# A change to a kernel

A Trainium2 kernel in Tile. Each change is traced through the code before it is run; then its result is given, and at the end why.

## The inputs

From the reference program:

~~~python
D_MODEL = 1024
BATCH = 1
SEQ = 256
DEPTH = 2
GRID_W = 64
CTX_LEN = 256
POOL_WIDTH = D_MODEL // 4
POOL_WINDOWS = (2, 4, 8, 16)
POOL_GROUPS = len(POOL_WINDOWS)
POOL_GROUP_DIM = POOL_WIDTH // POOL_GROUPS
HYENA_WIDTH = D_MODEL // 4
HYENA_SHORT = 3
HYENA_BANDS = 16
HYENA_EMB = 1 + 2 * HYENA_BANDS
HYENA_FILTER_HIDDEN = 64
HYENA_TARGET = 1e-2
HYENA_FAST_DECAY_PCT = 0.3
HYENA_SLOW_DECAY_PCT = 1.5
DIFF_HEADS = 4
DIFF_WIDTH = D_MODEL // 2
DIFF_V_DIM = DIFF_WIDTH // DIFF_HEADS
DIFF_HEAD_DIM = DIFF_V_DIM // 2
DIFF_QK_WIDTH = DIFF_HEADS * 2 * DIFF_HEAD_DIM
ROPE_FREQS = DIFF_HEAD_DIM // 4
ROPE_THETA = 10000.0
Q_BLOCK = 128
MIX_WIDTH = POOL_WIDTH + HYENA_WIDTH + DIFF_WIDTH
HYENA_OFF = POOL_WIDTH
ATT_OFF = POOL_WIDTH + 3 * HYENA_WIDTH
IN_WIDTH = ATT_OFF + 2 * DIFF_QK_WIDTH + DIFF_WIDTH
D_FF = ((8 * D_MODEL // 3 + 127) // 128) * 128
N_EXPERTS = 8
TOP_K = 2
D_FF_EXPERT = 7 * D_MODEL // 2
N_DENSE = (DEPTH + 1) // 2
N_MOE = DEPTH // 2
~~~

The reference program's inputs, by name, type and shape:

~~~text
x: float32 [1, 256, 1024]
c: float32 [1, 1024]
ctx: float32 [1, 256, 1024]
c_ctx: float32 [1024]
mod_w: float32 [2, 1024, 6144]
mod_b: float32 [2, 6144]
norm1_g: float32 [2, 1024]
norm2_g: float32 [2, 1024]
w_in: float32 [2, 1024, 2560]
w_out: float32 [2, 1024, 1024]
pool_lin: float32 [2, 4, 64, 64]
pool_scale: float32 [2, 256]
hy_short_w: float32 [2, 3, 768]
hy_short_b: float32 [2, 768]
hy_f_w1: float32 [2, 33, 64]
hy_f_b1: float32 [2, 64]
hy_f_freq1: float32 [2, 64]
hy_f_w2: float32 [2, 64, 64]
hy_f_b2: float32 [2, 64]
hy_f_freq2: float32 [2, 64]
hy_f_w3: float32 [2, 64, 512]
hy_bias: float32 [2, 256]
qk_norm_g: float32 [2, 2, 64]
diff_lambda: float32 [2, 4, 64]
subln_g: float32 [2, 128]
ffn_w_gate: float32 [1, 1024, 2816]
ffn_w_up: float32 [1, 1024, 2816]
ffn_w_down: float32 [1, 2816, 1024]
router_w: float32 [1, 1024, 8]
moe_w_gate: float32 [1, 8, 1024, 3584]
moe_w_up: float32 [1, 8, 1024, 3584]
moe_w_down: float32 [1, 8, 3584, 1024]
~~~

## The kernel

This version passes the check below. Parts that the changes do not touch are left out, as marked.

~~~python
import math
from contextlib import ExitStack
import numpy as np
import concourse.bacc as bacc
import concourse.bass as bass
import concourse.tile as tile
from concourse import mybir
from concourse.bass_utils import run_bass_kernel_spmd
F32 = mybir.dt.float32
F32R = mybir.dt.float32r
I32 = mybir.dt.int32
AF = mybir.ActivationFunctionType
OP = mybir.AluOpType
AX = mybir.AxisListType
P = 128
D = 1024
KD = D // P
L = 256
T = 2 * L
HID = 64
NF = 22
FE = 3584
NFT = FE // 512
NE = 8
# ... lines 25 to 30 stand in the diff
    def add(self, name, a):
        a = np.asarray(a, np.float32)
        a = a.reshape(a.shape[0], -1)
# ... lines 34 to 39 left out
        return np.ascontiguousarray(np.concatenate(self.parts, axis=1))
def shape_tables():
# ... lines 42 to 52 left out
    c.add("ct", fold(np.cos(phi)))
    c.add("st", fold(np.sin(phi)))
    c.add("ift_c", fold(np.cos(phi).T))
    c.add("ift_s", fold(np.sin(phi).T))
# ... lines 57 to 64 stand in the diff
    cs, sn = np.zeros((64, L)), np.zeros((64, L))
    for d in range(64):
        ang = (pos[d // 32] * inv_freq[d % 16]).astype(f32).astype(np.float64)
# ... lines 68 to 75 left out
    for g, win in enumerate((2, 4, 8, 16)):
# ... lines 77 to 79 left out
    sel = np.zeros((P, 2))
# ... lines 81 to 127 left out
def lay_out(i):
    tabs, par = shape_tables(), parameter_columns(i)
# ... lines 130 to 142 left out
    down = np.asarray(i["ffn_w_down"][0])
# ... lines 144 to 149 left out
    a["ed"] = np.ascontiguousarray(w.transpose(0, 1, 2, 4, 3, 5).reshape(NE, NFT, 2, P, 2048))
    return a, tabs.at, par.at
class Trunk:
    def __init__(self, nc, tc, ap, out, tab_at, par_at, dump=None):
        self.nc, self.tc, self.ap, self.out = nc, tc, ap, out
# ... lines 155 to 171 stand in the diff
        self.nc.sync.dma_start(t, self.ap["tabs"][:rows, lo:hi])
        return t
    def par(self, name):
        lo, hi = self.par_at[name]
        return self.pars[:, lo:hi]
    def tmp(self, tag, bufs=2, w=T, dt=F32):
        return self.temps.tile([P, T], dt, name=self.name(tag), tag=tag, bufs=bufs)[:, :w]
    def block(self, tag, w=T, dt=F32):
        return self.blocks.tile([P, T], dt, name=self.name(tag), tag=tag, bufs=1)[:, :w]
    def weight(self, src, n=1024):
        nc = self.nc
        raw = self.ring.tile([P, 1024], F32, name=self.name("raw"), tag="raw", bufs=6)[:, :n]
        nc.sync.dma_start(raw, src)
        hi = self.ring.tile([P, 1024], F32R, name=self.name("wh"), tag="wh", bufs=3)[:, :n]
        lo = self.ring.tile([P, 1024], F32R, name=self.name("wl"), tag="wl", bufs=3)[:, :n]
        nc.scalar.copy(hi, raw)
        nc.vector.tensor_sub(lo, raw, hi.bitcast(F32))
        return hi, lo
    def split(self, src, hi, lo):
        self.nc.scalar.copy(hi, src)
        self.nc.vector.tensor_sub(lo, src, hi.bitcast(F32))
    def three(self, ps, w, x, start, stop):
        mm = self.nc.tensor.matmul
        mm(ps, w[0], x[0], start=start, stop=False)
        mm(ps, w[0], x[1], start=False, stop=False)
        mm(ps, w[1], x[0], start=False, stop=stop)
# ... lines 198 to 201 left out
        nc.vector.tensor_scalar(v, ms, scale, EPS, op0=OP.mult, op1=OP.add)
        nc.scalar.activation(y, v, AF.Ln)
        nc.scalar.activation(y, y, AF.Exp, scale=-0.5)
# ... lines 205 to 208 left out
    def exp_tables(self):
        self.tc.keep_in_program_order(self.nc.scalar.preload_act_table_set("natural_log_exp_and_others"))
    def load(self, es):
        nc, tc = self.nc, self.tc
        pool = lambda name, **k: es.enter_context(tc.tile_pool(name=name, bufs=1, **k))
        self.keep = pool("keep")
        self.psum = pool("psum", space=bass.MemoryType.PSUM)
# ... lines 216 to 234 stand in the diff
        both = self.pars[:, lo:lo + 2 * KD]
        sc = self.keep.tile([P, 2 * KD], F32, name="silu_c")
        nc.scalar.activation(sc, both, AF.Exp, scale=-1.0)
        nc.vector.tensor_scalar(sc, sc, 1.0, None, op0=OP.add)
        nc.vector.reciprocal(sc, sc)
        nc.vector.tensor_mul(sc, sc, both)
        self.cvec = self.pre.tile([P, KD, 32], F32, name="cvec")
        nc.gpsimd.memset(self.cvec, 0.0)
        for j in range(2):
            nc.vector.tensor_copy(self.cvec[:, :, j], sc[:, j * KD:(j + 1) * KD])
# ... lines 245 to 254 stand in the diff
                    nc.tensor.matmul(ps[g:g + 32], self.cvec[:, k], w[:, kk], start=k < 4, stop=k >= 4,
# ... lines 256 to 262 stand in the diff
            nc.vector.tensor_add(self.modT[l][:, 4 * ct:4 * ct + 4], p2.rearrange("p (b s) -> p b s", s=2),
                                 mb.unsqueeze(2).to_broadcast([P, 4, 2]))
    def sine(self, dst, a):
# ... lines 266 to 272 left out
        c3 = 2.0 * math.pi - c1 - c2
        nc.vector.scalar_tensor_tensor(r, n, -c1, a, op0=OP.mult, op1=OP.add)
        nc.vector.scalar_tensor_tensor(r, n, -c2, r, op0=OP.mult, op1=OP.add)
# ... lines 276 to 294 stand in the diff
            nc.tensor.matmul(ps, w, src, start=True, stop=True)
            a = self.tmp("t2", w=L)
# ... lines 297 to 312 stand in the diff
                for b in range(2):
                    c = slice(2 * t + b, 2 * t + b + 1)
                    for d in range(2):
                        nc.tensor.matmul(tot[:, c], ha[:, d * L + b * P:d * L + (b + 1) * P], self.ones[:, 0:1],
                                         start=d == 0, stop=d == 1)
            part = self.pre.tile([P, 4], F32, name=f"ksum{l}")
            nc.vector.tensor_scalar(part, tot, float(L), None, op0=OP.mult)
            nc.vector.tensor_add(self.ksc[:, l], part[:, 0:2], part[:, 2:4])
# ... lines 321 to 327 stand in the diff
                    nc.scalar.copy(self.kf[l][:, f, j], ps)
    def lambdas(self):
        nc = self.nc
        lv = self.par("dlam")[:64].rearrange("p (l j) -> p l j", l=2)
        pr = self.pre.tile([64, 2, 2], F32, name="lamp")
        nc.vector.tensor_mul(pr, lv[:, :, 0::2], lv[:, :, 1::2])
        ps = self.aux(4)
        nc.tensor.matmul(ps, self.ones[:64], pr.rearrange("p l j -> p (l j)"), start=True, stop=True)
        e = self.pre.tile([P, 4], F32, name="lame")
        nc.scalar.activation(e, ps, AF.Exp)
        self.nlam = self.pre.tile([P, 2], F32, name="nlam")
        for l in range(2):
            init = 0.8 - 0.6 * math.exp(-0.3 * l)
            nc.vector.tensor_sub(self.nlam[:, l:l + 1], e[:, 2 * l + 1:2 * l + 2], e[:, 2 * l:2 * l + 1])
            nc.vector.tensor_scalar(self.nlam[:, l:l + 1], self.nlam[:, l:l + 1], -init, None, op0=OP.add)
# ... lines 343 to 359 left out
        ps = self.aux(w)
# ... lines 361 to 364 left out
    def normed(self, l, which, w=T):
        nc = self.nc
        r, a, b = self.norm(l, which, w)
# ... lines 368 to 387 stand in the diff
        sq = self.tmp("t1", w=w)
        nc.scalar.activation(sq, ps, AF.Square)
        z = self.block(f"{'qk'[j]}{h}", w)
        nc.scalar.copy(z, ps)
        ms = self.aux(w)
        nc.tensor.matmul(ms, self.bones, sq, start=True, stop=True)
        sw = self.aux(L)
        nc.tensor.matmul(sw, self.permg[j], z[:, :L], start=True, stop=True)
        r = self.rstd(ms, 1.0 / 64.0)
        a, b = self.tmp("t2", w=L), self.tmp("t1", w=L)
        nc.vector.tensor_mul(b, sw, self.rope_s)
        nc.vector.tensor_mul(a, z[:, :L], self.gcos[j])
        nc.vector.tensor_add(a, a, b)
        nc.vector.tensor_mul(z[:, :L], a, r[:, :L])
        if w > L:
            nc.vector.scalar_tensor_tensor(z[:, L:], z[:, L:], self.par(f"qkg{l}{j}"), r[:, L:], op0=OP.mult, op1=OP.mult)
        return z
    def attend(self, l, h, qt, q, k, v, o):
# ... lines 406 to 421 stand in the diff
        nc.vector.tensor_scalar(e[:, 1, :nk], e[:, 1, :nk], st[:, 6:7], None, op0=OP.mult)
        nc.vector.scalar_tensor_tensor(e[:, 0, :nk], e[:, 0, :nk], st[:, 4:5], e[:, 1, :nk], op0=OP.mult, op1=OP.add)
        pt = self.aux(nk)
        for b in range(nk // P):
# ... lines 426 to 434 left out
    def head_out(self, l, h, o, w):
        nc = self.nc
        sq = self.tmp("t1", w=w)
        nc.scalar.activation(sq, o, AF.Square)
        ms = self.aux(w)
        nc.tensor.matmul(ms, self.ones, sq, start=True, stop=True)
        r = self.rstd(ms, 1.0 / P)
        t = self.tmp("t2", w=w)
        nc.vector.scalar_tensor_tensor(t, o, self.subg, r, op0=OP.mult, op1=OP.mult)
        hi, lo = self.block(f"q{h}", w, F32R), self.block(f"k{h}", w, F32R)
        self.split(t, hi, lo)
        return hi, lo
    def short_conv(self, l, j, ps, w):
# ... lines 448 to 450 left out
        nc.scalar.activation(y, ps, AF.Identity, bias=self.par(f"sb{l}")[:, j:j + 1], scale=sw[:, 6 + j:7 + j])
        y3, p3 = (a.rearrange("p (s t) -> p s t", t=L) for a in (y, ps))
        nc.vector.scalar_tensor_tensor(y3[:, :, 1:], p3[:, :, :L - 1], sw[:, j:j + 1], y3[:, :, 1:], op0=OP.mult, op1=OP.add)
        nc.vector.scalar_tensor_tensor(y3[:, :, :L - 1], p3[:, :, 1:], sw[:, 12 + j:13 + j], y3[:, :, :L - 1], op0=OP.mult, op1=OP.add)
        return y
# ... lines 456 to 462 stand in the diff
        for t in range(2):
            ps = self.aux(w)
            for s in range(ns):
                for b in range(2):
# ... lines 467 to 473 stand in the diff
            for ps, tabl in ((uc, self.ct), (us, self.st)):
                for t in range(2):
                    nc.tensor.matmul(ps, tabl[:, t, fs], ut[:, t, :w], start=t == 0, stop=t == 1)
            kc, ks = (self.kf[l][:, f, j].unsqueeze(1).to_broadcast([P, ns, L]) for j in range(2))
            y = self.temps.tile([P, 2, T], F32, name=self.name("yf"), tag="e", bufs=2)
            tt = self.tmp("t1", w=w)
            v3 = lambda a: a.rearrange("p (s c) -> p s c", c=L)
# ... lines 481 to 487 left out
            for b in range(2):
                for s in range(ns):
                    c = s * L + b * P
# ... lines 491 to 502 stand in the diff
        return out
    def pool_block(self, l, b, ps, w):
        nc = self.nc
        ns, W = w // L, L + 2 * PAD
        v3 = lambda a: a.rearrange("p (s t) -> p s t", t=L)
        wide = lambda tag: self.temps.tile([P, 2, W], F32, name=self.name(tag), tag=tag, bufs=1)[:, :ns]
# ... lines 509 to 513 left out
        add = nc.gpsimd.tensor_add
# ... lines 515 to 530 left out
        po = self.aux(w)
        nc.tensor.matmul(po, self.par(f"lin{l}")[:, b * P:(b + 1) * P], d, start=True, stop=True)
        t = self.tmp("t2", w=w)
        nc.vector.tensor_scalar(t, po, self.par(f"pscale{l}")[:, b:b + 1], None, op0=OP.mult)
# ... lines 535 to 541 stand in the diff
        for j in range(2):
            g = self.par(f"qkg{l}{j}")
# ... lines 544 to 553 stand in the diff
                ts = slice(t * P, (t + 1) * P)
                for kk in range(2):
                    kb = 2 * c + kk
                    f = slice(kk * 512, (kk + 1) * 512)
                    xh, xl = xm[kb]
                    first, last = kb == 0, kb == KD - 1
# ... lines 560 to 563 left out
        for t in range(4):
            vt = self.block(f"v{t}")
            nc.scalar.copy(vt, pv[t])
            v.append(vt)
        self.dump(f"k{l}", k)
        self.dump(f"q{l}", q)
# ... lines 570 to 585 stand in the diff
        nc = self.nc
        x = self.x[k]
        for s in range(w // L):
            c = slice(s * L, (s + 1) * L)
            nc.vector.scalar_tensor_tensor(x[:, c], ps[:, c], gate[:, k, s:s + 1], x[:, c], op0=OP.mult, op1=OP.add)
    def merge(self, l, ym, w):
        order = [4, 5, 6, 7, 0, 1, 2, 3]
        gate = self.modT[l][:, 16:24]
        for d in range(KD):
            wh, wl = self.weight(self.ap[f"wout{l}"][d])
            ps = self.mm(w)
            for n, k in enumerate(order):
                c = slice(k * P, (k + 1) * P)
# ... lines 599 to 629 stand in the diff
        rw = self.par("router").rearrange("p (k e) -> p k e", k=KD)
        for t in range(2):
            for k in range(KD):
                nc.tensor.matmul(ps[:, t], xf[k][:, t * P:(t + 1) * P], rw[:, k], start=k == 0, stop=k == KD - 1)
# ... lines 634 to 661 left out
        M, G, t2 = small("routed"), small("comb"), small("comb2")
# ... lines 663 to 692 left out
    def selection(self, e, base, dst):
        for t in range(2):
            self.nc.vector.tensor_scalar(dst[:, t], self.iota[:, base:base + P], self.rank[:, t, e:e + 1],
                                         self.M[:, t, e:e + 1], op0=OP.is_equal, op1=OP.mult)
    def gather(self, pair, base=0):
        nc, mp = self.nc, self.moe
# ... lines 699 to 705 stand in the diff
                for j in range(2):
# ... lines 707 to 718 stand in the diff
        nc.scalar.copy(hi, raw)
        nc.vector.tensor_sub(lo, raw, hi.bitcast(F32))
        return hi, lo
    def slot_gate(self, e, sel):
        nc, mp = self.nc, self.moe
        ps = self.aux(L + 2)
        for t in range(2):
            nc.tensor.transpose(ps[:, t * P:(t + 1) * P], sel[:, t].bitcast(F32), self.ident)
        back = mp.tile([P, L], F32R, name=self.name("back"), tag="back", bufs=2)
        nc.scalar.copy(back, ps[:, :L])
        pg = self.aux(2)[:, 0:1]
        for t in range(2):
            nc.tensor.matmul(pg, sel[:, t].bitcast(F32), self.G[:, t, e:e + 1], start=t == 0, stop=t == 1)
        g = mp.tile([P, 1], F32, name=self.name("sg"), tag="sg", bufs=2)
        nc.vector.tensor_copy(g, pg)
        return g, back
    def hidden(self, pg, pu, dt):
        nc, mp = self.nc, self.moe
        h = mp.tile([P, 512], F32, name=self.name("h"), tag="h", bufs=2)
        nc.scalar.activation(h, pg, AF.Silu)
        nc.vector.tensor_mul(h, h, pu)
        pt = self.aux()
        for j in range(4):
            nc.tensor.transpose(pt[:, j * P:(j + 1) * P], h[:, j * P:(j + 1) * P], self.ident)
        return pt
    def scatter(self, ye, back, gate):
        nc = self.nc
        for d in range(0, KD, 2):
            ps = self.aux()
            for j in range(2):
                c = slice((d + j) * P, (d + j + 1) * P)
                for i in range(2):
                    nc.tensor.matmul(ps[:, j * L:(j + 1) * L], ye[i][:, c], back, start=i == 0, stop=i == 1)
            for j in range(2):
                x = self.x[d + j][:, :L]
# ... lines 754 to 803 stand in the diff
        for pair in range(NE // 2):
            sel, xg = self.gather(pair, base=P)
# ... lines 806 to 835 stand in the diff
                self.expert_out(pd, sg, back)
    def store(self):
        for k in range(KD):
            self.nc.sync.dma_start(self.out[:, k], self.x[k][:, :L])
    def run(self, upto=99):
        nc, tc = self.nc, self.tc
        with ExitStack() as es:
            self.load(es)
# ... lines 844 to 855 stand in the diff
                self.perm, self.bones = self.table(self.pre, "perm"), self.table(self.pre, "bones")
                self.icnt = self.table(self.pre, "icnt").rearrange("p (b t) -> p b t", b=2)
# ... lines 858 to 885 stand in the diff
                xf = []
                for k in range(KD):
                    t = self.x[k][:, L:]
                    nc.vector.tensor_mul(t, self.x[k][:, :L], r)
                    nc.scalar.activation(t, t, AF.Identity, bias=b[:, k, 0:1], scale=a[:, k, 0:1])
# ... lines 891 to 898 stand in the diff
            self.experts()
            self.store()
# ... lines 901 to 904 left out
def build(arrays, tab_at, par_at, upto=99, dumps=None):
# ... lines 906 to 908 left out
    def dump(name, tiles):
        if dumps is not None and name in dumps:
            w = tiles[0].shape[-1]
            o = nc.dram_tensor(f"dump_{name}", (P, len(tiles), w), F32, kind="ExternalOutput").ap()
            for i, t in enumerate(tiles):
                nc.sync.dma_start(o[:, i], t)
# ... lines 915 to 918 left out
def kernel(**inputs):
    inputs = {k: np.asarray(v) for k, v in inputs.items()}
    arrays, tab_at, par_at = lay_out(inputs)
# ... lines 922 to 925 left out
~~~

## The check

Each version is built for the chip and then run in the instruction-level simulator with its race detector on. The run must end, and the outputs must be finite and agree with the reference within bounds. A version can fail by a data race, a semaphore race, a deadlock, NaN or inf, wrong values, a read of memory that it has not written, or a refusal by the build. The simulator fills memory that was never written with NaN and refuses most reads of bytes that still belong to an earlier tile. Tile gives a tile its slot at its first write; tiles of one tag take their slots in the order in which the code first writes them, while other ready work may be reordered; a deadlock over slots is found when the kernel is built. The race detector takes semaphore waits and drains, with what follows from them, as order. Queue order serves between TensorE's matmuls and transposes, except in the row-tile case below; on another engine it does not order a compute instruction's write after an earlier compute instruction's read, whatever the distance. It also counts as data races, when nothing orders them, two engines on one PSUM bank and 32-partition quadrant, reads included; two matmuls from different row tiles of one tiling mode into one bank and quadrant; and two Pool instructions in which different Q7 cores both read or both write the same 16 partitions, the cores being counted from each operand's start partition. A wait on an engine's compute instruction covers its earlier compute instructions. Most reads of SBUF or PSUM bytes last written under another tensor's name are refused, padding included.

## Change 1, to the kernel above

~~~diff
--- before.py
+++ after.py
@@ -25,6 +25,7 @@
 EPS = 1e-6
 MAGIC = 1.5 * 2.0 ** 23
 PAD = 8
+MMB, AUX, RAW = 3, 2, 10
 class Columns:
     def __init__(self):
         self.at, self.parts, self.n = {}, [], 0
@@ -57,8 +58,6 @@
     lo, hi = math.log(100.0) / 1.5, math.log(100.0) / 0.3
     deltas = np.linspace(lo, hi, 256).astype(f32)[None]
     dec = np.exp((-tt * deltas).astype(f32).astype(np.float64))
-    dec = np.stack([dec, dec], axis=1)
-    dec[0, 1] = 0.0
     c.add("decay", fold(dec))
     inv_freq = np.power(10000.0, -np.arange(16) / 16.0).astype(f32)
     pos = np.stack([t // 64, t % 64]).astype(f32)
@@ -155,17 +154,19 @@
         self.tab_at, self.par_at = tab_at, par_at
         self.dump = dump or (lambda name, t: None)
         self.n = 0
+        self.pending, self.turn = [], 0
     def name(self, s):
         self.n += 1
         return f"{s}_{self.n}"
     def mm(self, w=T):
-        t = self.psum.tile([P, 512], F32, name=self.name("mm"), tag="mm", bufs=3)
+        t = self.psum.tile([P, 512], F32, name=self.name("mm"), tag="mm", bufs=MMB)
         return t[:, :w]
     def aux(self, w=512):
-        t = self.psum.tile([P, 512], F32, name=self.name("aux"), tag="aux", bufs=3)
+        t = self.psum.tile([P, 512], F32, name=self.name("aux"), tag="aux", bufs=AUX)
         return t[:, :w]
-    def wide(self):
-        return self.psum.tile([P, 1024], F32, name=self.name("wide"), tag="wide", bufs=1)
+    def sc(self, w=512):
+        t = self.psum.tile([P, 512], F32, name=self.name("sc"), tag="sc", bufs=8 - AUX - MMB)
+        return t[:, :w]
     def table(self, pool, name, rows=P):
         lo, hi = self.tab_at[name]
         t = pool.tile([rows, hi - lo], F32, name=f"tab_{name}")
@@ -216,19 +217,19 @@
         n = self.ap["par"].shape[1]
         self.pars = self.keep.tile([P, n], F32, name="pars")
         nc.sync.dma_start(self.pars, self.ap["par"])
-        self.x = []
-        for k in range(KD):
-            t = self.keep.tile([P, T], F32, name=f"x{k}")
-            nc.sync.dma_start(t, self.ap["x"][:, k])
-            self.x.append(t)
+        self.x = [self.keep.tile([P, T], F32, name=f"x{k}") for k in range(KD)]
         self.ident = self.table(self.keep, "ident")
         self.ones = self.table(self.keep, "ones")
         self.sel = self.table(self.keep, "sel")
         self.modT = [self.keep.tile([P, 48, 2], F32, name=f"modT{l}") for l in range(2)]
         nc.scalar.preload_act_table_set("natural_log_exp_and_others")
+    def load_x(self):
+        for k in range(KD):
+            self.nc.sync.dma_start(self.x[k], self.ap["x"][:, k])
     def load_pre(self, es):
         pool = lambda name: es.enter_context(self.tc.tile_pool(name=name, bufs=1))
-        self.pre, self.ring, self.blocks, self.temps = pool("pre"), pool("ring"), pool("blocks"), pool("temps")
+        self.normp, self.ring, self.blocks = pool("normp"), pool("ring"), pool("blocks")
+        self.pre, self.temps = pool("pre"), pool("temps")
     def conditioning(self):
         nc = self.nc
         lo = self.par_at["c"][0]
@@ -245,10 +246,16 @@
     def modulation(self, l, parts):
         nc = self.nc
         for ct in [2 * j + h for j in parts for h in range(2)]:
-            ps = self.aux()
+            self.modulation_columns(l, ct)
+    def modulation_columns(self, l, ct, tags=("modw",), psum=None):
+            nc = self.nc
+            psum = psum or self.aux
+            ps = psum()
             for q in range(4):
-                w = self.ring.tile([P, 2, 512], F32, name=self.name("modw"), tag="modw", bufs=2)
-                nc.sync.dma_start(w, self.ap[f"mod{l}"][ct * 4 + q].rearrange("p (k f) -> p k f", k=2))
+                w = self.ring.tile([P, 1024], F32, name=self.name("modw"), tag=tags[q % len(tags)],
+                                   bufs=2 if tags[q % len(tags)] == "modw" else 6)
+                nc.sync.dma_start(w, self.ap[f"mod{l}"][ct * 4 + q])
+                w = w.rearrange("p (k f) -> p k f", k=2)
                 for kk in range(2):
                     k = 2 * q + kk
                     g = 32 * (k % 4)
@@ -256,7 +263,7 @@
                                      tile_position=(0, g))
             row = self.tmp("t1")
             nc.scalar.copy(row, ps)
-            p2 = self.aux(8)
+            p2 = psum(8)
             for b in range(4):
                 nc.tensor.matmul(p2[:, 2 * b:2 * b + 2], row[:, b * P:(b + 1) * P], self.sel, start=True, stop=True)
             mb = self.par(f"mod_b{l}")[:, 4 * ct:4 * ct + 4]
@@ -276,19 +283,11 @@
         nc.vector.scalar_tensor_tensor(r, n, -c3, r, op0=OP.mult, op1=OP.add)
         nc.vector.tensor_scalar(r, r, 3.1415925, -3.1415925, op0=OP.min, op1=OP.max)
         nc.scalar.activation(dst, r, AF.Sin)
-    def filters(self):
-        nc = self.nc
-        self.ct = self.table(self.pre, "ct").rearrange("p (a f) -> p a f", a=2)
-        self.st = self.table(self.pre, "st").rearrange("p (a f) -> p a f", a=2)
-        self.kf = [self.pre.tile([P, 2, 2, L], F32, name=f"kf{l}") for l in range(2)]
-        self.ksc = self.pre.tile([P, 2, 2], F32, name="ksc")
+    def filter_net(self):
+        nc = self.nc
         feat = self.block("v0", L)
         lo, hi = self.tab_at["feat"]
         nc.sync.dma_start(feat[:33], self.ap["tabs"][:33, lo:hi])
-        decay = [self.block(f"v{1 + t}") for t in range(2)]
-        lo, hi = self.tab_at["decay"]
-        for t in range(2):
-            nc.sync.dma_start(decay[t], self.ap["tabs"][:, lo + t * 512:lo + (t + 1) * 512])
         src = feat[:33]
         for j, w in ((1, self.par("w1")[:33]), (2, self.par("w2"))):
             ps = self.aux(L)
@@ -297,16 +296,30 @@
             nc.vector.tensor_scalar(a, ps, self.par(f"hy_f_b{j}"), self.par(f"hy_f_freq{j}"), op0=OP.add, op1=OP.mult)
             src = self.block(f"q{j}", L)
             self.sine(src, a)
+        return src
+    def filter_tables(self):
+        self.decay = self.block("v1")
+        lo, hi = self.tab_at["decay"]
+        self.nc.sync.dma_start(self.decay, self.ap["tabs"][:, lo:hi])
+        self.ct = self.table(self.pre, "ct").rearrange("p (a f) -> p a f", a=2)
+        self.st = self.table(self.pre, "st").rearrange("p (a f) -> p a f", a=2)
+    def filters(self, src):
+        nc, decay = self.nc, self.decay
+        self.kf = [self.pre.tile([P, 2, 2, L], F32, name=f"kf{l}") for l in range(2)]
+        self.ksc = self.pre.tile([P, 2, 2], F32, name="ksc")
         w3 = self.par("w3")
         for l in range(2):
             hs = [self.block(f"k{2 * l + t}") for t in range(2)]
-            tot = self.aux(4)
+            tot = self.sc(4)
             for t in range(2):
-                ps = self.aux()
+                ps = self.sc()
                 nc.tensor.matmul(ps, src[64 * l:64 * l + 64, t * P:(t + 1) * P], w3[64 * l:64 * l + 64],
                                  start=True, stop=True)
                 hd, ha = self.tmp("t1"), self.tmp("t2")
-                nc.vector.tensor_mul(hd, ps, decay[t])
+                v3 = lambda a: a.rearrange("p (d c) -> p d c", d=2)
+                nc.vector.tensor_mul(v3(hd), v3(ps), decay[:, t * L:(t + 1) * L].unsqueeze(1).to_broadcast([P, 2, L]))
+                if t == 0:
+                    nc.vector.memset(hd[0:1, L:], 0.0)
                 nc.scalar.activation(ha, hd, AF.Abs)
                 nc.vector.tensor_add(hs[t][:, :L], hd[:, :L], hd[:, L:])
                 nc.vector.tensor_sub(hs[t][:, L:], hd[:, :L], hd[:, L:])
@@ -321,7 +334,7 @@
             nc.vector.reciprocal(self.ksc[:, l], self.ksc[:, l])
             for f in range(2):
                 for j, tabl in enumerate((self.ct, self.st)):
-                    ps = self.aux(L)
+                    ps = self.sc(L)
                     for t in range(2):
                         nc.tensor.matmul(ps, tabl[:, t, f * P:(f + 1) * P], hs[t][:, j * L:(j + 1) * L],
                                          start=t == 0, stop=t == 1)
@@ -368,20 +381,27 @@
         xm = []
         for k in range(KD):
             t = self.tmp("t2", w=w)
-            nc.vector.tensor_mul(t, self.x[k][:, :w], r)
-            nc.scalar.activation(t[:, :L], t[:, :L], AF.Identity, bias=b[:, k, 0:1], scale=a[:, k, 0:1])
-            if w > L:
-                nc.vector.tensor_scalar(t[:, L:], t[:, L:], a[:, k, 1:2], b[:, k, 1:2], op0=OP.mult, op1=OP.add)
-            hi, lo = self.block(f"xh{k}", w, F32R), self.block(f"xl{k}", w, F32R)
-            self.split(t, hi, lo)
+            hi, lo = (self.normp.tile([P, T], F32R, name=self.name(n), tag=f"{n}{k}")[:, :w] for n in ("xh", "xl"))
+            for j in range(w // L):
+                c = slice(j * L, (j + 1) * L)
+                aj, bj = a[:, k, j:j + 1], b[:, k, j:j + 1]
+                nc.vector.scalar_tensor_tensor(t[:, c], self.x[k][:, c], aj, r[:, c], op0=OP.mult, op1=OP.mult)
+                nc.scalar.activation(hi[:, c], t[:, c], AF.Identity, bias=bj)
+                nc.vector.scalar_tensor_tensor(lo[:, c], t[:, c], bj, hi[:, c].bitcast(F32), op0=OP.add, op1=OP.subtract)
             xm.append((hi, lo))
         return xm
-    def project(self, src, xm, w, k_outer=False):
-        wh, wl = self.weight(src)
-        ps = self.mm(w)
+    def project(self, src, xm, w):
+        return self.projects([src], xm, w)[0]
+    def projects(self, srcs, xm, w):
+        self.turn += len(srcs)
+        if self.pending and self.turn % 2:
+            self.modulation_columns(*self.pending.pop(0))
+        ws = [s if isinstance(s, tuple) else self.weight(s) for s in srcs]
+        ps = [self.mm(w) for _ in srcs]
         for k in range(KD):
             c = slice(k * P, (k + 1) * P)
-            self.three(ps, (wh[:, c], wl[:, c]), (xm[k][0][:, :w], xm[k][1][:, :w]), k == 0, k == KD - 1)
+            for p, (wh, wl) in zip(ps, ws):
+                self.three(p, (wh[:, c], wl[:, c]), (xm[k][0][:, :w], xm[k][1][:, :w]), k == 0, k == KD - 1)
         return ps
     def qk_block(self, l, j, h, ps, w):
         nc = self.nc
@@ -406,16 +426,16 @@
         nc = self.nc
         qs = slice(qt * P, (qt + 1) * P)
         k0, nk = (0, T) if qt < 2 else (L, L)
-        s = self.wide().rearrange("p (m k) -> p m k", m=2)
+        s = [self.sc(nk) for _ in range(2)]
         for m in range(2):
             r = slice(64 * m, 64 * m + 64)
-            nc.tensor.matmul(s[:, m, :nk], q[h][r, qs], k[h][r, k0:k0 + nk], start=True, stop=True)
+            nc.tensor.matmul(s[m], q[h][r, qs], k[h][r, k0:k0 + nk], start=True, stop=True)
         st = self.temps.tile([P, 8], F32, name=self.name("st"), tag="st", bufs=4)
-        nc.vector.tensor_reduce(st[:, 0:2], s[:, :, :nk], axis=AX.X, op=OP.max, negate=True)
-        nc.vector.tensor_scalar(st[:, 0:2], st[:, 0:2], 0.125, None, op0=OP.mult)
         e = self.temps.tile([P, 2, T], F32, name=self.name("e"), tag="e", bufs=2)
         for m in range(2):
-            nc.scalar.activation(e[:, m, :nk], s[:, m, :nk], AF.Exp, bias=st[:, m:m + 1], scale=0.125,
+            nc.vector.tensor_reduce(st[:, m:m + 1], s[m], axis=AX.X, op=OP.max, negate=True)
+            nc.vector.tensor_scalar(st[:, m:m + 1], st[:, m:m + 1], 0.125, None, op0=OP.mult)
+            nc.scalar.activation(e[:, m, :nk], s[m], AF.Exp, bias=st[:, m:m + 1], scale=0.125,
                                  accum_out=st[:, 2 + m:3 + m])
         nc.vector.reciprocal(st[:, 4:6], st[:, 2:4])
         nc.vector.tensor_mul(st[:, 6:7], st[:, 5:6], self.nlam[:, l:l + 1])
@@ -456,7 +476,7 @@
     def hyena(self, l, hy, w):
         nc = self.nc
         ns = w // L
-        x0, u = hy[0:2], hy[4:6]
+        u = hy[4:6]
         for b in range(2):
             nc.vector.tensor_mul(u[b], u[b], hy[2 + b])
         ut = self.temps.tile([P, 2, T], F32, name=self.name("ut"), tag="e", bufs=2)
@@ -467,7 +487,7 @@
                     c = s * L + b * P
                     nc.tensor.transpose(ps[:, c:c + P], u[b][:, s * L + t * P:s * L + (t + 1) * P], self.ident)
             nc.scalar.copy(ut[:, t, :w], ps)
-        acc = [self.mm(w) for _ in range(2)]
+        acc = [self.sc(w) for _ in range(2)]
         for f in range(2):
             fs = slice(f * P, (f + 1) * P)
             uc, us = self.aux(w), self.aux(w)
@@ -491,12 +511,15 @@
                     for j, tabl in enumerate((self.ift_c, self.ift_s)):
                         nc.tensor.matmul(acc[b][:, s * L:(s + 1) * L], y[:, j, c:c + P], tabl[:, f],
                                          start=f == 0 and j == 0 and s == 0, stop=f == 1 and j == 1 and s == ns - 1)
-        out = []
+        return acc
+    def hyena_out(self, l, hy, acc, w):
+        nc = self.nc
+        u, out = hy[4:6], []
         for b in range(2):
             t1, t2 = self.tmp("t1", w=w), self.tmp("t2", w=w)
             nc.vector.tensor_scalar(t1, u[b], self.par(f"hbias{l}")[:, b:b + 1], None, op0=OP.mult)
             nc.vector.scalar_tensor_tensor(t2, acc[b], self.ksc[:, l, b:b + 1], t1, op0=OP.mult, op1=OP.add)
-            nc.vector.tensor_mul(t2, t2, x0[b])
+            nc.vector.tensor_mul(t2, t2, hy[b])
             hi, lo = self.block(f"hy{2 + b}", w, F32R), self.block(f"hy{4 + b}", w, F32R)
             self.split(t2, hi, lo)
             out.append((hi, lo))
@@ -535,7 +558,9 @@
         hi, lo = self.block(f"ph{b}", w, F32R), self.block(f"pl{b}", w, F32R)
         self.split(t, hi, lo)
         return hi, lo
-    def mixer(self, l, xm):
+    def mixer_weights(self, l):
+        return [self.weight(self.ap[f"win{l}"][12 + h]) for h in range(3)]
+    def mixer(self, l, xm, early):
         nc = self.nc
         w = T if l == 0 else L
         win = self.ap[f"win{l}"]
@@ -544,10 +569,10 @@
             nc.vector.tensor_scalar(self.gcos[j], self.rope_c, g, None, op0=OP.mult)
             nc.vector.tensor_scalar(self.permg[j], self.perm, g, None, op0=OP.mult)
         nc.vector.tensor_scalar(self.subg, self.par(f"subg{l}"), 0.2 + 0.6 * math.exp(-0.3 * l), None, op0=OP.mult)
-        k = [self.qk_block(l, 1, h, self.project(win[12 + h], xm, T), T) for h in range(4)]
+        first = self.projects(early, xm, T)
+        k = [self.qk_block(l, 1, h, first[h] if h < 3 else self.project(win[12 + h], xm, T), T) for h in range(4)]
         q = [self.qk_block(l, 0, h, self.project(win[8 + h], xm, w), w) for h in range(4)]
-        two = self.wide()
-        pv = [two[:, :512], two[:, 512:], self.mm(), self.mm()]
+        pv = [self.sc(), self.sc(), self.mm(), self.mm()]
         for c in range(4):
             wh, wl = self.weight(win[16 + c])
             for t in range(4):
@@ -570,16 +595,27 @@
         self.dump(f"v{l}", v)
         ym = [None] * 8
         hy = [None] * 6
-        for h in range(4):
-            o = self.temps.tile([P, T], F32, name=self.name("o"), tag="o", bufs=2)[:, :w]
-            for qt in range(w // P):
-                self.attend(l, h, qt, q, k, v, o)
-            ym[4 + h] = self.head_out(l, h, o, w)
-        for j in (4, 2, 5, 3, 0, 1):
+        def conv(j):
             hy[j] = self.short_conv(l, j, self.project(win[2 + j], xm, w), w)
-        ym[2:4] = self.hyena(l, hy, w)
-        for b in range(2):
+        def spectral():
+            hy.append(self.hyena(l, hy, w))
+        def pooling(b):
             ym[b] = self.pool_block(l, b, self.project(win[b], xm, w), w)
+        fill = [(conv, 4), (conv, 2), (conv, 5), (conv, 3), (spectral,), (conv, 0), (conv, 1), (pooling, 0), (pooling, 1)]
+        nq = w // P
+        for n in range(4 * nq):
+            h, qt = divmod(n, nq)
+            if qt == 0:
+                o = self.temps.tile([P, T], F32, name=self.name("o"), tag="o", bufs=2)[:, :w]
+            self.attend(l, h, qt, q, k, v, o)
+            if qt == nq - 1:
+                ym[4 + h] = self.head_out(l, h, o, w)
+            if n % 2 or nq == 2:
+                f, *a = fill.pop(0)
+                f(*a)
+        for f, *a in fill:
+            f(*a)
+        ym[2:4] = self.hyena_out(l, hy, hy[6], w)
         self.dump(f"ym{l}", [y[0].bitcast(F32) for y in ym])
         return ym
     def residual(self, k, ps, gate, w):
@@ -599,31 +635,40 @@
                 self.three(ps, (wh[:, c], wl[:, c]), ym[k], n == 0, n == KD - 1)
             self.residual(d, ps, gate, w)
             self.sumsq(d, w)
-    def dense(self, xm):
+    def dense(self):
         nc = self.nc
         gate = self.modT[0][:, 40:48]
-        tags = [f"{a}{h}" for a in "qkv" for h in range(4)] + [f"hy{j}" for j in range(4)]
-        for g0, n in ((0, 8), (8, 8), (16, 6)):
-            hs = []
-            for f in range(n):
-                pg = self.project(self.ap["fg"][g0 + f], xm, T)
-                pu = self.project(self.ap["fu"][g0 + f], xm, T)
-                s = self.tmp("t1")
-                nc.scalar.activation(s, pg, AF.Silu)
-                nc.vector.tensor_mul(s, s, pu)
-                hi, lo = self.block(tags[2 * f], T, F32R), self.block(tags[2 * f + 1], T, F32R)
-                self.split(s, hi, lo)
-                hs.append((hi, lo))
+        tags = [f"{a}{h}" for a in "qkv" for h in range(4)] + [f"hy{j}" for j in range(6)] + ["ph0", "pl0", "ph1", "pl1"]
+        blocks = [self.ap[n][f] for f in range(NF) for n in ("fg", "fu")]
+        early = [self.weight(b) for b in blocks[:3]]
+        xm = self.normed(0, 2)
+        hs, ready = [], self.projects(early, xm, T)
+        def up(f):
+            while len(ready) < 2:
+                ready.append(self.project(blocks[2 * f + len(ready)], xm, T))
+            pg, pu = ready.pop(0), ready.pop(0)
+            s = self.tmp("t1")
+            nc.scalar.activation(s, pg, AF.Silu)
+            nc.vector.tensor_mul(s, s, pu)
+            pair = [self.block(tags[(2 * f + i) % len(tags)], T, F32R) for i in range(2)]
+            self.split(s, *pair)
+            hs.append(pair)
+        def down(g0, n):
             for d in range(KD):
                 src = self.ap["fd"][g0 // 8, d] if n == 8 else self.ap["fd2"][d]
                 wh, wl = self.weight(src, n * P)
                 ps = self.mm()
                 for k in range(n):
                     c = slice(k * P, (k + 1) * P)
-                    self.three(ps, (wh[:, c], wl[:, c]), hs[k], k == 0, k == n - 1)
+                    self.three(ps, (wh[:, c], wl[:, c]), hs[g0 + k], k == 0, k == n - 1)
                 self.residual(d, ps, gate, T)
                 if g0 == 16:
                     self.sumsq(d)
+        for f in range(NF):
+            up(f)
+            if f in (8, 16):
+                down(f - 8, 8)
+        down(16, 6)
     def route(self, xf):
         nc, mp = self.nc, self.moe
         ps = self.aux(2 * NE).rearrange("p (t e) -> p t e", t=2)
@@ -699,7 +744,7 @@
         sel = mp.tile([P, 2, 2 * P], F32R, name=self.name("sel"), tag="sel", bufs=2)
         for j in range(2):
             self.selection(2 * pair + j, base, sel[:, :, j * P:(j + 1) * P])
-        xg = [mp.tile([P, KD, 2 * P], F32R, name=self.name("xg"), tag=f"xg{i}", bufs=2) for i in range(2)]
+        xg = [[mp.tile([P, KD, P], F32R, name=self.name("xg"), tag=f"xg{i}", bufs=3) for i in range(2)] for _ in range(2)]
         for i, src in enumerate((self.th, self.tl)):
             for k in range(0, KD, 2):
                 ps = self.aux()
@@ -707,12 +752,14 @@
                     for t in range(2):
                         nc.tensor.matmul(ps[:, j * L:(j + 1) * L], src[t][:, (k + j) * P:(k + j + 1) * P], sel[:, t],
                                          start=t == 0, stop=t == 1)
+                p4 = ps.rearrange("p (j e s) -> p j e s", j=2, e=2)
                 copy = nc.scalar.copy if i == 0 else nc.vector.tensor_copy
-                copy(xg[i][:, k:k + 2], ps.rearrange("p (j s) -> p j s", j=2))
+                for e in range(2):
+                    copy(xg[e][i][:, k:k + 2], p4[:, :, e])
         return sel, xg
     def expert_weight(self, src):
         nc = self.nc
-        raw = self.mring.tile([P, 2048], F32, name=self.name("mraw"), tag="mraw", bufs=8)
+        raw = self.mring.tile([P, 2048], F32, name=self.name("mraw"), tag="mraw", bufs=RAW)
         nc.sync.dma_start(raw, src)
         hi = self.mring.tile([P, 2048], F32R, name=self.name("mwh"), tag="mwh", bufs=3)
         lo = self.mring.tile([P, 2048], F32R, name=self.name("mwl"), tag="mwl", bufs=3)
@@ -754,50 +801,68 @@
                 nc.vector.scalar_tensor_tensor(x, ps[:, j * L:(j + 1) * L], gate[:, d + j, 0:1], x, op0=OP.mult, op1=OP.add)
     def expert_out(self, pd, sg, back):
         nc, mp = self.nc, self.moe
-        yf = mp.tile([P, D], F32, name=self.name("yf"), tag="yf", bufs=1)
-        nc.vector.tensor_scalar(yf, pd, sg, None, op0=OP.mult)
         ye = [mp.tile([P, D], F32R, name=self.name("ye"), tag=f"ye{i}", bufs=1) for i in range(2)]
-        self.split(yf, *ye)
+        for n in range(2):
+            c = slice(n * 512, (n + 1) * 512)
+            nc.scalar.activation(ye[0][:, c], pd[n], AF.Copy, scale=sg)
+            nc.vector.scalar_tensor_tensor(ye[1][:, c], pd[n], sg, ye[0][:, c].bitcast(F32), op0=OP.mult, op1=OP.subtract)
         self.scatter(ye, back, self.modT[1][:, 40:48])
     def experts(self):
         nc, mp = self.nc, self.moe
         ap = self.ap
-        for pair in range(NE // 2):
-            sel, xg = self.gather(pair)
-            for j in range(2):
-                e = 2 * pair + j
-                ss = slice(j * P, (j + 1) * P)
-                pd = self.wide()
-                for ft in range(NFT):
-                    g = []
-                    for w in ("eg", "eu"):
-                        ps = self.mm()
-                        for half in range(2):
-                            wh, wl = self.expert_weight(ap[w][e, ft, half])
-                            for kk in range(4):
-                                k = 4 * half + kk
-                                f = slice(kk * 512, (kk + 1) * 512)
-                                nc.tensor.matmul(ps, xg[0][:, k, ss], wh[:, f], start=k == 0, stop=False)
-                                nc.tensor.matmul(ps, xg[0][:, k, ss], wl[:, f], start=False, stop=False)
-                                nc.tensor.matmul(ps, xg[1][:, k, ss], wh[:, f], start=False, stop=k == KD - 1)
-                        g.append(ps)
-                    pt = self.hidden(*g, F32R)
-                    ht = [mp.tile([P, 512], F32R, name=self.name("ht"), tag=f"ht{i}", bufs=2) for i in range(2)]
-                    self.split(pt, *ht)
-                    for half in range(2):
-                        wh, wl = self.expert_weight(ap["ed"][e, ft, half])
-                        for kk in range(2):
-                            k = 2 * half + kk
-                            hc = slice(k * P, (k + 1) * P)
-                            first, last = ft == 0 and k == 0, ft == NFT - 1 and k == 3
-                            for n in range(2):
-                                f = slice(kk * 1024 + n * 512, kk * 1024 + (n + 1) * 512)
-                                ps = pd[:, n * 512:(n + 1) * 512]
-                                nc.tensor.matmul(ps, ht[0][:, hc], wh[:, f], start=first, stop=False)
-                                nc.tensor.matmul(ps, ht[0][:, hc], wl[:, f], start=False, stop=False)
-                                nc.tensor.matmul(ps, ht[1][:, hc], wh[:, f], start=False, stop=last)
-                sg, back = self.slot_gate(e, sel[:, :, ss])
-                self.expert_out(pd, sg, back)
+        pairs, downs = {}, {}
+        def up(e, ft):
+            if e // 2 not in pairs:
+                pairs[e // 2] = self.gather(e // 2)
+            xg = pairs[e // 2][1][e % 2]
+            g = []
+            for w in ("eg", "eu"):
+                ps = self.mm()
+                for half in range(2):
+                    wh, wl = self.expert_weight(ap[w][e, ft, half])
+                    for kk in range(4):
+                        k = 4 * half + kk
+                        f = slice(kk * 512, (kk + 1) * 512)
+                        nc.tensor.matmul(ps, xg[0][:, k], wh[:, f], start=k == 0, stop=False)
+                        nc.tensor.matmul(ps, xg[0][:, k], wl[:, f], start=False, stop=False)
+                        nc.tensor.matmul(ps, xg[1][:, k], wh[:, f], start=False, stop=k == KD - 1)
+                g.append(ps)
+            h = mp.tile([P, 512], F32, name=self.name("h"), tag="h", bufs=2)
+            nc.scalar.activation(h, g[0], AF.Silu)
+            nc.vector.tensor_mul(h, h, g[1])
+            return h
+        def down(e, ft, h):
+            pt = self.aux()
+            for j in range(4):
+                nc.tensor.transpose(pt[:, j * P:(j + 1) * P], h[:, j * P:(j + 1) * P], self.ident)
+            ht = [mp.tile([P, 512], F32R, name=self.name("ht"), tag=f"ht{i}", bufs=2) for i in range(2)]
+            self.split(pt, *ht)
+            if ft == 0:
+                downs[e] = [self.sc(), self.sc()]
+            pd = downs[e]
+            for half in range(2):
+                wh, wl = self.expert_weight(ap["ed"][e, ft, half])
+                for kk in range(2):
+                    k = 2 * half + kk
+                    hc = slice(k * P, (k + 1) * P)
+                    first, last = ft == 0 and k == 0, ft == NFT - 1 and k == 3
+                    for n in range(2):
+                        f = slice(kk * 1024 + n * 512, kk * 1024 + (n + 1) * 512)
+                        ps = pd[n]
+                        nc.tensor.matmul(ps, ht[0][:, hc], wh[:, f], start=first, stop=False)
+                        nc.tensor.matmul(ps, ht[0][:, hc], wl[:, f], start=False, stop=False)
+                        nc.tensor.matmul(ps, ht[1][:, hc], wh[:, f], start=False, stop=last)
+            if ft == NFT - 1:
+                sel = pairs[e // 2][0][:, :, (e % 2) * P:(e % 2 + 1) * P]
+                self.expert_out(pd, *self.slot_gate(e, sel))
+        steps = [(e, ft) for e in range(NE) for ft in range(NFT)]
+        behind = None
+        for e, ft in steps:
+            h = up(e, ft)
+            if behind:
+                down(*behind)
+            behind = (e, ft, h)
+        down(*behind)
     def overflow(self):
         nc, mp = self.nc, self.moe
         ap = self.ap
@@ -806,30 +871,30 @@
             for j in range(2):
                 e = 2 * pair + j
                 ss = slice(j * P, (j + 1) * P)
-                pd = self.wide()
+                pd = [self.sc(), self.sc()]
                 for ft in range(NFT):
                     g = []
                     for w in ("eg", "eu"):
                         ps = self.mm()
                         for half in range(2):
-                            raw = self.mring.tile([P, 2048], F32, name=self.name("mraw"), tag="mraw", bufs=8)
+                            raw = self.mring.tile([P, 2048], F32, name=self.name("mraw"), tag="mraw", bufs=RAW)
                             nc.sync.dma_start(raw, ap[w][e, ft, half])
                             for kk in range(4):
                                 k = 4 * half + kk
                                 for i in range(2):
-                                    nc.tensor.matmul(ps, xg[i][:, k, ss].bitcast(F32), raw[:, kk * 512:(kk + 1) * 512],
+                                    nc.tensor.matmul(ps, xg[j][i][:, k].bitcast(F32), raw[:, kk * 512:(kk + 1) * 512],
                                                      start=k == 0 and i == 0, stop=k == KD - 1 and i == 1)
                         g.append(ps)
                     pt = self.hidden(*g, F32)
                     ht = mp.tile([P, 512], F32, name=self.name("hf"), tag="h", bufs=2)
                     nc.scalar.copy(ht, pt)
                     for half in range(2):
-                        raw = self.mring.tile([P, 2048], F32, name=self.name("mraw"), tag="mraw", bufs=8)
+                        raw = self.mring.tile([P, 2048], F32, name=self.name("mraw"), tag="mraw", bufs=RAW)
                         nc.sync.dma_start(raw, ap["ed"][e, ft, half])
                         for kk in range(2):
                             k = 2 * half + kk
                             for n in range(2):
-                                nc.tensor.matmul(pd[:, n * 512:(n + 1) * 512], ht[:, k * P:(k + 1) * P],
+                                nc.tensor.matmul(pd[n], ht[:, k * P:(k + 1) * P],
                                                  raw[:, kk * 1024 + n * 512:kk * 1024 + (n + 1) * 512],
                                                  start=ft == 0 and k == 0, stop=ft == NFT - 1 and k == 3)
                 sg, back = self.slot_gate(e, sel[:, :, ss])
@@ -844,12 +909,16 @@
             with ExitStack() as pre:
                 self.load_pre(pre)
                 self.conditioning()
-                self.modulation(0, (0, 1))
+                self.lambdas()
+                h = self.filter_net()
+                self.exp_tables()
+                self.filter_tables()
+                self.load_x()
                 for k in range(KD):
                     self.sumsq(k)
-                self.lambdas()
-                self.filters()
-                self.exp_tables()
+                for ct in range(4):
+                    self.modulation_columns(0, ct, ("raw", "raw", "raw", "modw"), self.mm)
+                early = self.mixer_weights(0)
                 self.ift_c = self.table(self.pre, "ift_c").rearrange("p (a t) -> p a t", a=2)
                 self.ift_s = self.table(self.pre, "ift_s").rearrange("p (a t) -> p a t", a=2)
                 self.rope_c, self.rope_s = self.table(self.pre, "rope_c"), self.table(self.pre, "rope_s")
@@ -858,28 +927,26 @@
                 self.gcos = [self.pre.tile([P, L], F32, name=f"gcos{j}") for j in range(2)]
                 self.permg = [self.pre.tile([P, P], F32, name=f"permg{j}") for j in range(2)]
                 self.subg = self.pre.tile([P, 1], F32, name="subg")
-                self.dump("kf0", [self.kf[0].rearrange("p a b c -> p (a b c)")])
                 if upto < 1:
                     return
                 xm = self.normed(0, 1)
+                self.filters(h)
+                self.pending = [(0, ct) for ct in range(4, 12)]
                 self.dump("xm0", [a[0].bitcast(F32) for a in xm])
-                ym = self.mixer(0, xm)
+                ym = self.mixer(0, xm, early)
                 if upto < 2:
                     return
-                self.modulation(0, (2, 3, 4))
                 self.merge(0, ym, T)
                 self.dump("x1", self.x)
-                xm = self.normed(0, 2)
-                self.modulation(0, (5,))
-                self.dense(xm)
+                self.pending = [(1, ct) for ct in range(12)]
+                self.dense()
                 self.dump("x2", self.x)
                 if upto < 3:
                     return
                 self.exp_tables()
-                self.modulation(1, (0, 1))
+                early = self.mixer_weights(1)
                 xm = self.normed(1, 1)
-                ym = self.mixer(1, xm)
-                self.modulation(1, (2, 3, 4, 5))
+                ym = self.mixer(1, xm, early)
                 self.merge(1, ym, L)
                 self.dump("x3", [x[:, :L] for x in self.x])
                 r, a, b = self.norm(1, 2, L)
@@ -891,8 +958,8 @@
                     xf.append(t)
                 if upto < 4:
                     return
+            self.mring = es.enter_context(tc.tile_pool(name="mring", bufs=1))
             self.moe = es.enter_context(tc.tile_pool(name="moe", bufs=1))
-            self.mring = es.enter_context(tc.tile_pool(name="mring", bufs=1))
             self.iota = self.table(self.moe, "iota")
             self.route(xf)
             self.th, self.tl = self.token_major(xf)
~~~

### Trace

1. The hunks, in order.
- Constants `MMB, AUX, RAW = 3, 2, 10`.
- `decay` table halves to one direction.
- `pending`, `turn` added. PSUM tags become mm 3, aux 2, sc 3; `wide` goes.
- `load_x` split out; new pool `normp`.
- `modulation_columns(l, ct)` writes `modT[l][:, 4*ct:4*ct+4]`, with tags `modw` or `raw`.
- `filters` split in three; `memset(hd[0:1, L:])` added; PSUM from `sc`.
- `normed` fused. `projects` pops `pending` on odd `turn`.
- `attend`: two `sc` tiles.
- `hyena` keeps `acc` in `sc`; `hyena_out` split off.
- `mixer`: early weights, `fill` list interleaved with attention.
- `dense`: 22 block tags, `up`/`down`.
- `gather`: `xg` per expert, 3 slots; `mraw` 10 slots.
- `expert_out` fused; `experts` pipelined by one step; `overflow` reindexed.
- `run`: `modulation` calls replaced by `pending` lists; pool order swapped.

2. PSUM total. 3 + 2 + (8 − 2 − 3) = 8 one-bank tiles, equal to the 8 banks the Trainium skill page "PSUM — Partial Sum Buffer" gives. It fits.

3. Who writes `modT[0]`? Columns for ct 0..3 come from the direct loop in `run`. The rest depend on `self.pending = [(0, ct) for ct in range(4, 12)]`, eight entries. The only consumer is `self.turn += len(srcs)` followed by `if self.pending and self.turn % 2:`, one pop per call. Do all eight get popped before the list is replaced? The calls in `mixer(0, ...)`, starting from `turn` = 0:
- `projects(early)`: turn 3, pops ct 4.
- k head 3: turn 4, none.
- q heads 0..3: turns 5, 6, 7, 8, popping ct 5 and ct 6.
- v uses `self.weight` directly, so `turn` stays at 8.
- conv 4, 2, 5, 3: turns 9..12, popping ct 7 and ct 8.
- `spectral`: no projection in the printed lines.
- conv 0, 1: turns 13, 14, popping ct 9.
- pooling 0, 1: turns 15, 16, popping ct 10.

With nq = 4, the odd n of 0..15 run eight `fill` entries and the trailing loop runs the ninth, so every entry is counted. The total 3 + 1 + 4 + 6 + 2 = 16 matches the final turn. The odd turns are 3, 5, 7, 9, 11, 13, 15: seven pops, because the three-source call passes over turn 1. `merge` calls `weight` and `mm` directly. Then `self.pending = [(1, ct) for ct in range(12)]` replaces the list with `(0, 11)` still in it. The removed `self.modulation(0, (5,))` wrote ct 10 and 11. Now `modT[0][:, 44:48]` has no writer.

4. Who reads those bytes? `dense` sets `gate = self.modT[0][:, 40:48]`, and `residual` reads `gate[:, k, s:s + 1]`. In `down(0, 8)`, d = 0..3 read columns 40..43, written by ct 10. d = 4..7 read columns 44..47. `keep` is the first pool opened and stays open, so no earlier tile owned those bytes and they hold the NaN fill. The line `scalar_tensor_tensor(x[:, c], ps[:, c], gate..., x[:, c], mult, add)` makes `x[4..7]` NaN. `sumsq(d)` at g0 = 16 passes it to the layer-1 norm, and `store` writes it out. This holds on every schedule.

5. Other `modT` readers. `merge(0)` reads 16:24 (ct 4, 5), popped at turns 3 and 5. Columns 24:40 (ct 6..9) are popped before `normed(0, 2)`. For layer 1, `dense` goes from turn 16 to 19, then makes 41 single calls up to turn 60. Odd turns 19, 21, ..., 41 pop all twelve entries before `normed(1, 1)`. These close.

6. `sc` slots in `mixer`. `acc` holds two of three from `spectral` until `hyena_out`. Can `attend` run on one slot? `s[0]` is written, reduced, read by Exp and released without needing `s[1]`, and `s[1]` then takes the slot. The two row-tile matmuls go to different live tiles, or to one bank behind the Exp read. `pv` uses two `sc` and two `mm` before `acc` exists. In `filters`, `tot` holds one slot while `ps` rotates through two. No cycle forms.

7. `aux` at 2 slots. `qk_block` (`ms`, `sw`), `hyena` (`uc`, `us`), `slot_gate` (`ps`, `pg`) and `modulation_columns` (`ps`, `p2`) each hold at most two. The tail of `attend` and the bodies of `sumsq` and `norm` are left out.

8. Early weights. Three `wh`/`wl` pairs fill the 3 slots until `projects(early)` consumes them into three `mm` tiles. What stands between in the code (`normed`, `filters`, a popped `modulation_columns`) never uses `wh`. The `raw` tag carries `bufs` 6 in both places. The fourth projection waits for `qk_block` to release `first[0]`, which needs nothing later.

9. `dense` indices and tags. `up(0)` takes blocks 0 and 1 and leaves block 2. `up(1)` adds `blocks[2 + 1]`, and `up(21)` takes 42 and 43. Tags are (2f + i) mod 22. f = 11 reuses the tags of f = 0, freed by `down(0, 8)` issued at f = 8. f = 16 reuses those of f = 5. f = 19..21 reuse those of f = 8..10, freed by `down(8, 8)` at f = 16. The rotation is sound.

10. Filters. `decay` is now [128, 512], sliced by t and broadcast over both directions. The memset on `hd[0:1, L:]` at t = 0 replaces `dec[0, 1] = 0.0` and precedes the Abs in code. `h` sits in block `q2` and is read by `filters` before `qk_block` rewrites that tag. `fold` is left out.

11. `normed` and `expert_out`. `hi = t + b` and `lo = (t + b) − hi` give the old split. In `expert_out` the VectorE read of `pd[n]` also reads `ye[0][:, c]`, so it waits for the ScalarE read of that bank. Whether `AF.Copy` takes a pointer `scale`: the Trainium skill page "ScalarE: Activation LUTs" allows scale as a per-partition operand for ACTIVATE.

12. Experts. `gather(1)` is issued in `up(2, 0)`. Per tag, its first `xg` tile takes slot 3 and its second waits for expert 0, whose reads are all earlier. `downs[e+1]` is first written after `expert_out(e)` in code. `h` has two live tiles for 2 slots. Space: `mraw` +16 KiB, `xg` 32 → 24 KiB, `yf` −4 KiB, net +4 KiB. The total cannot be formed from the printed lines.

13. Weighing. No slot cycle, bank conflict or overflow appears in the printed lines, so the build is expected to succeed. The one certain fault is the dropped entry `(0, 11)`. The first bad access is the `residual` read of `modT[0][:, 44]` in `down(0, 8)` at d = 4. Those bytes never belonged to another tile, so the read should return the NaN fill rather than be refused. The forecast is NaN in `x[4..7]` and then in the output.

Verdict before the run: it produces NaN or inf (chance of passing: 2 in 100).

### Result

The version read memory that it had not written, or went out of bounds.

~~~text
RuntimeError: Attempt to read data for sbuf tensor modT0_77 (id: 18) accessed memory that's uninitialized
~~~

## Trying a fix

Steps 3 and 4 found this fault: `modT0_77` in the message is `modT[0]`, whose columns 44:48 lose their writer when `(0, 11)` is discarded. The message gives no columns. The second assignment to `self.pending` must extend the list, so that `dense` issues ct 11 first.

~~~diff
--- before.py
+++ after.py
@@ -939,5 +939,5 @@
                 self.merge(0, ym, T)
                 self.dump("x1", self.x)
-                self.pending = [(1, ct) for ct in range(12)]
+                self.pending += [(1, ct) for ct in range(12)]
                 self.dense()
                 self.dump("x2", self.x)
~~~

The retained entry is popped at turn 19, in the early projections of `dense`, before `down(0, 8)` reads `gate`. Thirteen entries now use odd turns 19 to 43, and `dense` reaches 60, so layer 1 is still complete before `normed(1, 1)`. No tile tag or slot count changes. The remaining risk is a later fault, in the experts for example, that the stopped run never reached; it seems small. Chance of passing: 88 in 100.

The patched version passed the check.

The pass confirms that `+=` cures the fault: `(0, 11)` now has its write in `dense` before `down(0, 8)`. The patched version was not run on a chip. The risk of a later fault named in the forecast did not show in this check. "The second assignment" is the second in `run`; `__init__` holds an earlier one. Given up: ct 11 is issued in `dense` and not in the mixer, where the change meant it to be but never issued it. `projects` still pops at most one entry per call, which could be mended as well.

## Why change 1 failed

A work list drained by a counter elsewhere has to be empty, or be extended, at the line that assigns it anew. Before the change `self.modulation(0, (5,))` stood ahead of `dense` and wrote these columns by a direct call, whatever the count of projections.

A chip would be harmed: the `dense` update added to `x[4..7]` would be scaled by whatever those SBUF bytes held.

The trace in hindsight. The failure and its cause were forecast rightly, but not its form: the trace expected NaN, and the run stopped at the read. Step 3 decided it; seven pops for eight entries recounts correctly.

Step 4 is false in "makes `x[4..7]` NaN": the read was refused as uninitialized, so no value reached `x`, and the spread through `sumsq` and `store` that the step goes on to state did not occur. Step 13 is false in "should return the NaN fill rather than be refused", a guess about the simulator.

The first run started, which settles the slot and space doubts of steps 6, 7, 8 and 12 for the build. Step 5 rested on the left-out `norm` for columns 24:40, step 7 on left-out bodies, step 10 on `fold`. The patched version passed, so no second fault showed behind the first.

To carry over. When direct calls become a work list drained by a counter elsewhere, count the pops against the entries up to the line that reassigns the list, including calls that advance the counter by more than one. Here the read of columns left without a writer was refused at the read, before any NaN spread.
